# A change to a kernel

A Trainium2 kernel in Tile for eight cores. Each change is traced through the code before it is run; then its result is given, and at the end why.

## The inputs

From the reference program:

~~~python
D_MODEL = 2048
BATCH = 1
SEQ = 256
DEPTH = 1
HEAD_DIM = 128
N_HEADS = D_MODEL // HEAD_DIM
H_A = N_HEADS // 2
H_B = N_HEADS - H_A
D_A = H_A * HEAD_DIM
D_B = H_B * HEAD_DIM
D_PROJ = 3 * D_A + 3 * D_B + H_B
DILATED_PATTERNS = ((128, 1), (512, 4), (2048, 16))
NUM_BUCKETS = 32
MAX_DISTANCE = 2048
FOX_BLOCK = 128
D_FF = ((8 * D_MODEL // 3 + 127) // 128) * 128
RMS_EPS = 1e-6
NEG_INF = -1e30
ATTN_SCALE = HEAD_DIM ** -0.5
kernel_name = "hybrid_dilated_fox_macaron"
_drawn_inputs = setup_float32
def setup_float32(seed: int = 0) -> dict:
    key = jax.random.key(0)
    ks = jax.random.split(key, 17)
    f32 = jnp.float32
    def gain(k, shape):
        return (1.0 + 0.02 * jax.random.normal(k, shape)).astype(f32)
    x = jax.random.normal(ks[0], (BATCH, SEQ, D_MODEL), f32)
    ffn1_norm = gain(ks[1], (DEPTH, D_MODEL))
    ffn1_w_in = jax.random.normal(ks[2], (DEPTH, D_MODEL, 2 * D_FF), f32) * D_MODEL ** -0.5
    ffn1_w_out = jax.random.normal(ks[3], (DEPTH, D_FF, D_MODEL), f32) * D_FF ** -0.5
    mix_norm = gain(ks[4], (DEPTH, D_MODEL))
    w_in = jax.random.normal(ks[5], (DEPTH, D_MODEL, D_PROJ), f32) * D_MODEL ** -0.5
    q_norm_a = gain(ks[6], (DEPTH, HEAD_DIM))
    k_norm_a = gain(ks[7], (DEPTH, HEAD_DIM))
    q_norm_b = gain(ks[8], (DEPTH, HEAD_DIM))
    k_norm_b = gain(ks[9], (DEPTH, HEAD_DIM))
    forget_bias = (jnp.linspace(1.0, 4.0, H_B, dtype=f32)[None, :]
                   + 0.1 * jax.random.normal(ks[10], (DEPTH, H_B), f32))
    rel_bias_table = 0.5 * jax.random.normal(ks[11], (NUM_BUCKETS, H_A), f32)
    w_out = jax.random.normal(ks[12], (DEPTH, D_A + D_B, D_MODEL), f32) * (D_A + D_B) ** -0.5
    ffn2_norm = gain(ks[13], (DEPTH, D_MODEL))
    ffn2_w_in = jax.random.normal(ks[14], (DEPTH, D_MODEL, 2 * D_FF), f32) * D_MODEL ** -0.5
    ffn2_w_out = jax.random.normal(ks[15], (DEPTH, D_FF, D_MODEL), f32) * D_FF ** -0.5
    return {"x": x, "ffn1_norm": ffn1_norm, "ffn1_w_in": ffn1_w_in, "ffn1_w_out": ffn1_w_out,
            "mix_norm": mix_norm, "w_in": w_in, "q_norm_a": q_norm_a, "k_norm_a": k_norm_a,
            "q_norm_b": q_norm_b, "k_norm_b": k_norm_b, "forget_bias": forget_bias,
            "rel_bias_table": rel_bias_table, "w_out": w_out, "ffn2_norm": ffn2_norm,
            "ffn2_w_in": ffn2_w_in, "ffn2_w_out": ffn2_w_out}
def setup_float32(seed=0):
    import zlib
    import numpy as np
    out = dict(_drawn_inputs(seed))
    spreads = {}
    factors = {'ffn1_norm': 6.069,
     'mix_norm': 6.224,
     'q_norm_a': 8.0,
     'k_norm_a': 8.0,
     'q_norm_b': 8.0,
     'k_norm_b': 8.0,
     'ffn2_norm': 7.337}
    for name, (base, spread) in spreads.items():
        noise = np.random.default_rng([zlib.crc32(name.encode()), seed]).standard_normal(out[name].shape)
        drawn = base * np.exp(spread * noise) if base else spread * noise
        out[name] = __import__('jax').numpy.asarray(drawn.astype(out[name].dtype))
    for name, factor in factors.items():
        out[name] = (out[name] * factor).astype(out[name].dtype)
    return out
def setup_inputs():
    return {k: jnp.asarray(v).astype(jnp.bfloat16) for k, v in setup_float32(0).items()}
~~~

## The kernel

This version passes the check below.

~~~python
import math
import ml_dtypes
import numpy as np
import concourse.bass as bass
from concourse import mybir
BF = mybir.dt.bfloat16
FH = mybir.dt.float16
F32 = mybir.dt.float32
ACT = mybir.ActivationFunctionType
ALU = mybir.AluOpType
AX = mybir.AxisListType
D = 2048
FF = 5504
FS = FF // 8
EPS = 1e-6
NEG = -1e30
SCALE = 128 ** -0.5
SC = 1.0 / 32.0
GROUPS = [list(range(8))]
def input_shard_spec():
    return {}
def _bucket_table():
    d = np.arange(256)
    x = np.log(np.maximum(d.astype(np.float32), np.float32(1.0)) / np.float32(16)) / np.float32(math.log(128.0))
    large = np.minimum(16 + (x * np.float32(16)).astype(np.int32), 31)
    return np.where(d < 16, d, large)
def _consts():
    i = np.arange(128)
    c = np.eye(128, dtype=np.float32)
    tri = np.zeros((128, 256), np.float16)
    tri[:, 0:128] = i[:, None] <= i[None, :]
    tri[:, 128:256] = -1.0 * (i[:, None] > i[None, :])
    bucket = _bucket_table()
    dist = 255 - np.arange(384)
    ok = (dist >= 0) & (dist < 256)
    dd = np.clip(dist, 0, 255)
    cnt = (dd <= 128).astype(np.int64) + (dd % 4 == 0) + (dd % 16 == 0)
    live = ok & (cnt > 0)
    t = np.zeros((2, 34, 384), np.float32)
    for b in range(32):
        t[0, b] = live & (bucket[dd] == b)
    lc = np.where(live, np.log(np.maximum(cnt, 1)), NEG).astype(np.float32)
    hi = lc.astype(ml_dtypes.bfloat16).astype(np.float32)
    t[0, 32] = hi
    t[0, 33] = np.where(live, lc - hi, 0.0)
    t[1, 32] = np.where(ok, 0.0, NEG)
    flags = np.array([[0.0], [1.0]], np.float32)
    return c, tri, t.astype(ml_dtypes.bfloat16), flags
def kernel(tc, ins, outs):
    nc = tc.nc
    out = outs[0]
    cdat, ndat, tdat, fdat = _consts()
    idb_d = nc.inline_tensor(cdat.astype(ml_dtypes.bfloat16), name="idb_c")
    tri_d = nc.inline_tensor(ndat, name="tri_c")
    typ_d = nc.inline_tensor(tdat, name="typ")
    flag_d = nc.inline_tensor(fdat, name="flag_c")
    skew_d = nc.dram_tensor("skew", (2, 128 * 384 + 512), F32, kind="Internal")
    ET = mybir.EngineType
    with tc.sbuf_pool(name="wpool", bufs=1) as wp, tc.sbuf_pool(name="work", bufs=1) as wk, \
            tc.psum_pool(name="ps", bufs=1) as pp, \
            tc.manual_schedule(engines={ET.PE, ET.Activation, ET.DVE, ET.Pool, ET.SP}):
        idb = wp.tile([128, 128], BF, name="idb")
        nc.scalar.dma_start(out=idb[:], in_=idb_d[:, :])
        nc.scalar.preload_act_table_set("silu_and_others")
        def psum(dt=F32, tag="ps"):
            return pp.tile([128, 512 if dt == F32 else 1024], dt, name=tag, tag=tag, bufs=5 if tag == "ps" else 1)
        flight = []
        WINDOW = [4]
        HOLD = []
        SYNC = mybir.DependencyInfo(mybir.DependencyClass.Sync, mybir.DependencyReason.DATA)
        def hold(ins):
            HOLD[:] = [ins]
        def wload(dst, src):
            i = nc.sync.dma_start(out=dst, in_=src)
            for x in HOLD:
                tc.add_manual_dep(i.ins, x.ins.name, SYNC, reason="behind an exchange")
            HOLD.clear()
            if len(flight) >= WINDOW[0]:
                tc.add_manual_dep(i.ins, flight[-WINDOW[0]].ins.name,
                                  SYNC, reason="bound the queue")
            flight.append(i)
        def sload(dst, src):
            nc.sync.dma_start(out=dst, in_=src)
        xs = ins["x"][0]
        xf = wp.tile([128, 2, D], BF, name="xf", tag="xf")
        for h in range(2):
            for c in range(2):
                sload(xf[:, h, c * 1024:(c + 1) * 1024], xs[h * 128:(h + 1) * 128, c * 1024:(c + 1) * 1024])
        pid = nc.sync.partition_id()
        typ = pid // 4
        hp = pid % 4
        gpid = nc.gpsimd.partition_id()
        gtyp = gpid // 4
        ghp = gpid % 4
        g1r = wp.tile([16, 128], BF, name="g1r")
        nc.scalar.dma_start(out=g1r[:], in_=ins["ffn1_norm"][0].rearrange("(k p) -> k p", p=128))
        wt = wp.tile([128, 16, 2, 64], BF, name="wt")
        hid = wp.tile([128, 6, 256], BF, name="hid")
        w = wp.tile([128, 16, 2, 688], BF, name="w")
        wo = wp.tile([128, 6, D], BF, name="wo", tag="wo")
        wo2t = wp.tile([128, 4, 256], BF, name="wo2t")
        def load_win(key):
            src = ins[key][0]
            for c0, cw, ks in ((0, 256, [0, 2, 4, 8, 12, 16] if key == "ffn1_w_in" else range(0, 17, 4)), (256, 432, range(0, 17, 2))):
                for kc, nk in [(a, b - a) for a, b in zip(ks, ks[1:])]:
                    for gu in range(2):
                        wload(w[:, kc:kc + nk, gu, c0:c0 + cw],
                              src[kc * 128:(kc + nk) * 128, bass.ds(pid * FS + gu * FF + c0, cw)]
                              .rearrange("(k p) f -> p k f", p=128))
                        yield
        def load_wout(key):
            src = ins[key][0]
            for n in range(4):
                cs = slice(n * 512, (n + 1) * 512)
                for j in (0, 3):
                    nj = 3 if j == 0 else 2
                    wload(wo[:, j:j + nj, cs], src[bass.ds(pid * FS + j * 128, nj * 128), cs]
                          .rearrange("(j p) f -> p j f", p=128))
                r0 = 64 * (n // 2)
                wload(wo[r0:r0 + 48, 5, cs], src[bass.ds(pid * FS + 640, 48), cs])
        WO2 = []
        def load_wout_cols(key):
            src = ins[key][0][:, bass.ds(pid * 256, 256)].rearrange("(r q) f -> r q f", r=8)
            wo2 = wp.tile([128, 40, 256], BF, name="wo2", tag="wo")
            WO2.append(wo2)
            for r in range(8):
                wload(wo2[:, r * 5:r * 5 + 5, :], src[r, 0:640].rearrange("(j p) f -> p j f", p=128))
                yield
            for q in range(2):
                wload(wo2t[q * 64:q * 64 + 48, :, :], src[q::2, 640:688].rearrange("r p f -> p r f"))
                yield
        idh = wp.tile([128, 128], FH, name="idh")
        ihalf = wp.tile([128, 128], BF, name="ihalf")
        id2 = wp.tile([128, 128], BF, name="id2")
        epst = wp.tile([128, 1], F32, name="epst")
        onet = wp.tile([128, 1], F32, name="onet")
        onesb = wp.tile([128, 512], BF, name="onesb")
        tri = wp.tile([128, 2, 128], FH, name="tri")
        nc.vector.memset(onesb[:], 1.0)
        nc.gpsimd.memset(epst[:], EPS)
        nc.gpsimd.memset(onet[:], 1.0)
        mhalf = wp.tile([128, 2], F32, name="mhalf")
        nc.gpsimd.memset(mhalf[:], -0.5)
        def warm(n, cols=128):
            wu = psum()
            for _ in range(n):
                nc.tensor.matmul(wu[:, 0:cols], onesb[:, 0:128], onesb[:, 0:cols], start=True, stop=True)
        warm(7, 512)
        WINDOW[0] = 5
        for n, _ in enumerate(load_win("ffn1_w_in")):
            if n == 8:
                WINDOW[0] = 4
        load_wout("ffn1_w_out")
        WINDOW[0] = 5
        wq = wp.tile([128, 16, 770], BF, name="wq", tag="wq")
        wsrc = ins["w_in"][0]
        wm = wp.tile([128, 16, 256], BF, name="wm")
        def load_rest():
            for s in range(3):
                for kc in range(4):
                    wload(wq[:, kc * 4:kc * 4 + 4, s * 256:(s + 1) * 256],
                          wsrc[kc * 512:kc * 512 + 512, bass.ds(typ * 3072 + hp * 256 + s * 1024, 256)]
                          .rearrange("(k p) f -> p k f", p=128))
                    yield
            for q in range(4):
                wload(wm[:, q * 4:q * 4 + 4, :],
                      ins["w_out"][0][q * 512:(q + 1) * 512, bass.ds(pid * 256, 256)].rearrange("(k p) f -> p k f", p=128))
                yield
            yield from load_win("ffn2_w_in")
            yield from load_wout_cols("ffn2_w_out")
        LD = load_rest()
        for _ in range(4):
            next(LD)
        WINDOW[0] = 3
        LAST = {}
        rc = [wp.tile([128, 2, 8, 128], BF, name=f"rc{h}", tag=f"rc{h}") for h in range(2)]
        agm = [wp.tile([128, 8, 129], F32, name=f"agm{h}", tag=f"agm{h}") for h in range(2)]
        mxg = [wp.tile([128, 8, 256], BF, name="mxg0"), None]
        ag2 = [wp.tile([128, 8, 129], F32, name="ag20"), None]
        outs_a = [*rc, *agm, mxg[0], ag2[0]]
        keys_a = [("rc", 0, 0), ("rc", 0, 1), ("rc", 1, 0), ("rc", 1, 1), ("agm", 0), ("agm", 1), ("mxg", 0), ("ag2", 0)]
        sems = {}
        CC = [None]
        def bcast(key, dst, src):
            inc = CC[0].remote_dma_broadcast_einops(dst, src, remote_sem=sems[key], repeat="R p f -> S p R f")
            CC[0].wait_inc(sems[key], inc, acquire=[dst])
        def gather_rows(key, dst, mms, xprev, xprevg, gcol, xnew):
            sd = wk.tile([128, 129], F32, name="sd", bufs=2)
            sdh = sd[:].bitcast(FH)
            sq = wk.tile([128, 2, 128], BF, name="sqx", bufs=2)
            for fb in range(2):
                ps = psum()
                mms[fb](ps[:, 0:128])
                nc.vector.tensor_tensor(xnew[:, fb, :], ps[:, 0:128], xprev[:, fb, :], ALU.add)
                LAST["x"] = nc.scalar.activation(sq[:, fb, :], xnew[:, fb, :], ACT.Square, scale=SC * D ** -0.5)
                nc.vector.scalar_tensor_tensor(sdh[:, fb * 128:fb * 128 + 128], ps[:, 0:128], gf[:, gcol + fb:gcol + fb + 1],
                                               xprevg[:, fb, :], ALU.mult, ALU.add)
                yield
            pss = psum()
            for fb in range(2):
                nc.tensor.matmul(pss[:, 0:1], sq[:, fb, :], onesb[:, 0:1], start=(fb == 0), stop=(fb == 1))
            LAST["ss"] = nc.vector.tensor_copy(sd[:, 128:129], pss[:, 0:1])
            bcast(key, dst[:], sd[:])
            yield
        def token_scale(ag, name):
            mc = wp.tile([128, 1], F32, name="mc" + name)
            rs = wp.tile([128, 1], F32, name="rs" + name)
            nc.vector.tensor_reduce(mc[:], ag[:, :, 128:129].rearrange("p r a -> p (r a)"), AX.X, ALU.add)
            nc.vector.tensor_scalar(mc[:], mc[:], EPS * SC * SC, None, ALU.add)
            nc.gpsimd.tensor_tensor(rs[:], mc[:], mhalf[:, 0:1], ALU.pow)
            return mc, rs
        Rb = [wp.tile([128, 128], F32, name=f"Rb{h}") for h in range(2)]
        def split(dst, src, eng):
            eng.tensor_copy(dst[:, 0], src)
            eng.tensor_tensor(dst[:, 1], src, dst[:, 0], ALU.subtract)
        def split_scale(rs):
            r2 = wk.tile([128, 2, 1], BF, name="r2", bufs=2)
            split(r2, rs[:], nc.gpsimd)
            return r2
        def bcast_scale(h, r2):
            pr = psum(tag=("pv", "pk")[h])
            for i in range(2):
                nc.tensor.matmul(pr[:, 0:128], r2[:, i, :].to_broadcast([128, 128]), idb[:], start=(i == 0), stop=(i == 1))
            nc.scalar.copy(Rb[h][:], pr[:, 0:128])
        def swig2(h, dst, gate, up, n):
            R = Rb[h][0:n, :]
            nj = gate.shape[1] if len(gate.shape) == 3 else 0
            if nj:
                R = R.unsqueeze(1).to_broadcast([n, nj, 128])
            shp = [n, nj, 128] if nj else [n, 128]
            gr = wk.tile(shp, F32, name="gr", tag=f"gr{nj}", bufs=2)
            ur = wk.tile(shp, F32, name="ur", tag=f"ur{nj}", bufs=2)
            nc.vector.tensor_tensor(gr[:], gate, R, ALU.mult)
            nc.scalar.activation(gr[:], gr[:], ACT.Silu)
            nc.vector.tensor_tensor(ur[:], up, R, ALU.mult)
            nc.vector.tensor_tensor(dst, gr[:], ur[:], ALU.mult)
        def swig_g(h, dst, b0):
            swig2(h, dst, b0[:, 0:256].rearrange("p (j t) -> p j t", j=2),
                  b0[:, 256:512].rearrange("p (j t) -> p j t", j=2), 128)
        def swig_t(h, d5, d5b, bt):
            up = wk.tile([48, 128], F32, name="upt", tag="upt")
            nc.scalar.copy(up[:], bt[64:112, 0:128])
            swig2(h, d5, bt[0:48, 0:128], up[:], 48)
            nc.scalar.copy(d5b, d5)
        def in_group(g, rhs, h):
            ts = th[h]
            b0, bt = psum(), psum()
            cols = [w[:, :, 0, 512:640], w[:, :, 1, 512:640], wt[:].rearrange("p k a b -> p k (a b)")]
            for i, wv in enumerate(cols):
                o = (b0[:, 0:128], b0[:, 128:256], bt[:, 0:128])[i]
                for k in range(16):
                    nc.tensor.matmul(o, wv[:, k], rhs(k), start=(k == 0), stop=(k == 15))
                if i == 1:
                    swig2(h, hid[:, 4, ts], b0[:, 0:128], b0[:, 128:256], 128)
                if i == 2:
                    swig_t(h, hid[0:48, 5, ts], hid[64:112, 5, ts], bt)
                yield
        hT = wp.tile([128, 16, 256], FH, name="hT")
        def in_group_k(g, tss, rsx=()):
            bs = [psum() for _ in tss]
            for k in range(16):
                for i in range(4):
                    c0 = g * 256 + (i % 2) * 128
                    for b0, ts in zip(bs, tss):
                        nc.tensor.matmul(b0[:, i * 128:(i + 1) * 128], w[:, k, i // 2, c0:c0 + 128], hT[:, k, ts],
                                         start=(k == 0 and i == 0), stop=(k == 15), skip_group_check=True)
            for h, rs in enumerate(rsx):
                bcast_scale(h, rs)
            later = [lambda h=h, b0=b0, ts=ts: swig_g(h, hid[:, g * 2:g * 2 + 2, ts], b0)
                     for h, (b0, ts) in enumerate(zip(bs, tss))]
            later[0]()
            return later[1]
        def out1(h, stream=False):
            ts = th[h]
            snds = [wk.tile([128, 8, 128], BF, name="snd", tag="snd", bufs=4) for _ in range(2)]
            pss = [[psum(tag="pq"), psum(tag="pk")], [psum(tag="pv"), psum()]]
            def tails(p, last):
                for i in range(4):
                    for q in range(2):
                        c = ((q * 4 + i) * 2 + p) * 128
                        r = slice(64 * q, 64 * q + 48)
                        nc.tensor.matmul(pss[p][q][:, i * 128:(i + 1) * 128], wo[r, 5, c:c + 128], hid[r, 5, ts],
                                         start=(not last and i == 0), stop=last, skip_group_check=True)
            def evac(p, q):
                d = snds[p][:, q * 4:q * 4 + 4, :].rearrange("p s t -> p (s t)")
                nc.scalar.copy(d[:, 0:288], pss[p][q][:, 0:288])
                LAST["out"] = nc.vector.tensor_copy(d[:, 288:512], pss[p][q][:, 288:512])
            for p, q in (((0, 0), (1, 0), (0, 1), (1, 1)) if stream else ((0, 0), (0, 1), (1, 0), (1, 1))):
                late = p == 0 or stream
                if not late and q == 0:
                    tails(p, False)
                for ii in range(2):
                    for js in (range(4), range(4, 5)):
                        for i in (2 * ii, 2 * ii + 1):
                            c = ((q * 4 + i) * 2 + p) * 128
                            for j in js:
                                nc.tensor.matmul(pss[p][q][:, i * 128:(i + 1) * 128], wo[:, j, c:c + 128], hid[:, j, ts],
                                                 start=(late and i == 0 and j == 0), stop=(not late and j == 4),
                                                 skip_group_check=True)
                    if ii == 0:
                        yield
                if late and q == 1:
                    tails(p, True)
                for qq in ([q] if not late else [0, 1] if q == 1 else []):
                    evac(p, qq)
                if q == 1:
                    key = ("rc", h, p)
                    inc = CC[0].remote_dma_broadcast_einops(rc[h][:, p], snds[p][:], remote_sem=sems[key],
                                                            rearrange="R p S f -> S p R f")
                    CC[0].wait_inc(sems[key], inc, acquire=[rc[h][:, p]])
                yield
        def chain1(h):
            def mm(fb):
                def f(ps):
                    for r in range(8):
                        nc.tensor.matmul(ps, ihalf[:], rc[h][:, fb, r, :], start=(r == 0), stop=(r == 7))
                return f
            yield from gather_rows(("agm", h), agm[h], [mm(0), mm(1)], xT[:, h], xTg[:, h], 0, x1[h])
            for fb in range(2):
                nc.vector.tensor_scalar_mul(x1g[h][:, fb, :], x1[h][:, fb, :], gf[:, 2 + fb:3 + fb])
        def chain2(h):
            def mm(fb):
                def f(ps):
                    for k in range(16):
                        nc.tensor.matmul(ps, wm[:, k, fb * 128:fb * 128 + 128],
                                         mxg[h][:, k // 2, (k % 2) * 128:(k % 2) * 128 + 128],
                                         start=(k == 0), stop=(k == 15))
                return f
            yield from gather_rows(("ag2", h), ag2[h], [mm(0), mm(1)], x1[h], x1g[h], 2, x2[h])
        def drain(g):
            for _ in g:
                pass
        def go(g, n=1):
            for _ in range(n):
                next(g, None)
        x1 = [wp.tile([128, 2, 128], F32, name=f"x1{h}") for h in range(2)]
        x1g = [wp.tile([128, 2, 128], F32, name=f"x1g{h}") for h in range(2)]
        x2 = [wp.tile([128, 2, 128], F32, name=f"x2{h}") for h in range(2)]
        xT = wp.tile([128, 2, 2, 128], BF, name="xT")
        xTg = wp.tile([128, 2, 2, 128], F32, name="xTg")
        gf = wp.tile([128, 4], F32, name="gf")
        th = [slice(0, 128), slice(128, 256)]
        with tc.collective(replica_groups=GROUPS, shared_outs=[t[:] for t in outs_a], sems=len(keys_a)) as cc:
            sems.update(zip(keys_a, cc.sems))
            CC[0] = cc
            gT = wp.tile([128, 16], F32, name="gT")
            ptg = psum(BF)
            nc.tensor.transpose(ptg[:, 0:16], g1r[:], idb[0:16, 0:16])
            nc.vector.tensor_scalar_mul(gT[:], ptg[:, 0:16], SC)
            for n, (kk, h) in enumerate(((0, 0), (0, 1), (1, 0), (1, 1), (2, 0), (2, 1), (3, 0), (3, 1))):
                if True:
                    px = psum(tag=("ps", "ps", "ps", "ps", "pq", "pk", "pv", "ps")[n])
                    for k in range(4):
                        kf = kk * 4 + k
                        nc.tensor.matmul(px[:, k * 128:(k + 1) * 128], xf[:, h, kf * 128:(kf + 1) * 128], idb[:],
                                         start=True, stop=True)
                    dst = hT[:, kk * 4:kk * 4 + 4, h * 128:(h + 1) * 128]
                    if n in (0, 2, 3, 5, 7):
                        nc.vector.tensor_tensor(dst, px[:].rearrange("p (k t) -> p k t", k=4),
                                                gT[:, kk * 4:kk * 4 + 4].unsqueeze(2).to_broadcast([128, 4, 128]),
                                                ALU.mult)
                    else:
                        for k in range(4):
                            nc.scalar.activation(dst[:, k, :], px[:, k * 128:(k + 1) * 128], ACT.Copy,
                                                 scale=gT[:, kk * 4 + k:kk * 4 + k + 1])
            rsx = []
            for h in range(2):
                s2 = wk.tile([128, 2], F32, name="s2", bufs=2)
                j0 = wk.tile([128, 1024], BF, name="j0", tag="snd", bufs=4)
                j1 = wk.tile([128, 1024], BF, name="j1", tag="snd", bufs=4)
                nc.scalar.activation(j0[:], xf[:, h, 0:1024], ACT.Square, scale=SC * D ** -0.5, accum_out=s2[:, 0:1])
                nc.vector.tensor_tensor_reduce(j1[:], xf[:, h, 1024:2048], xf[:, h, 1024:2048], SC * SC / D, EPS * SC * SC,
                                               ALU.mult, ALU.add, s2[:, 1:2])
                rs = wk.tile([128, 1], F32, name="rsx", bufs=2)
                nc.gpsimd.tensor_tensor(rs[:], s2[:, 0:1], s2[:, 1:2], ALU.add)
                nc.gpsimd.tensor_tensor(rs[:], rs[:], mhalf[:, 0:1], ALU.pow)
                rsx.append(split_scale(rs))
            tys = wp.tile([34, 384], BF, name="tys")
            rel = wp.tile([34, 2], BF, name="rel")
            fb = wp.tile([128, 2], BF, name="fb")
            flag = wp.tile([128, 1], F32, name="flag")
            gsel = wp.tile([128, 4], BF, name="gsel")
            nc.gpsimd.memset(rel[:], 1.0)
            nc.gpsimd.dma_start(out=tys[:], in_=typ_d[bass.ds(gtyp, 1), :, :].rearrange("a p f -> (a p) f"))
            nc.gpsimd.dma_start(out=rel[0:32, :], in_=ins["rel_bias_table"][:, bass.ds(ghp * 2, 2)])
            nc.gpsimd.memset(wt[:, :, :, 48:64], 0.0)
            xo = wp.tile([128, 2, 256], BF, name="xo")
            for h in range(2):
                nc.gpsimd.tensor_copy(xo[:, h, :], xf[:, h, bass.ds(gpid * 256, 256)])
            gcol = wp.tile([128, 4], BF, name="gcol")
            for i, key in enumerate(("mix_norm", "ffn2_norm")):
                nc.gpsimd.dma_start(out=gcol[:, i * 2:i * 2 + 2],
                                    in_=ins[key][0, bass.ds(gpid * 256, 256)].rearrange("(b p) -> p b", p=128))
            nc.gpsimd.memset(wo2t[:], 0.0)
            hs2 = [wp.tile([128, 256], BF, name=f"hs2{h}") for h in range(2)]
            for h in range(2):
                nc.gpsimd.memset(hs2[h][:], 0.0)
            gq = wp.tile([128, 2], F32, name="gq")
            hTr = [lambda k: hT[:, k, th[0]], lambda k: hT[:, k, th[1]]]
            in_group_k(0, th, rsx)()
            nc.vector.tensor_copy(idh[:], idb[:])
            nc.vector.tensor_scalar_mul(ihalf[:], idb[:], 0.5)
            nc.vector.tensor_scalar_mul(id2[:], idb[:], 2.0)
            bias = wp.tile([128, 2, 256], F32, name="bias")
            g1B = in_group_k(1, th)
            rows = []
            for i in range(2):
                pb = psum(tag=("pq", "ps")[i])
                nc.tensor.matmul(pb[:, 0:384], rel[:, i:i + 1].to_broadcast([34, 128]), tys[:], start=True, stop=True)
                row = wk.tile([128, 384], F32, name="row", bufs=2)
                nc.vector.tensor_copy(row[:], pb[:, 0:384])
                rows.append(row)
            for q in range(2):
                for gu, eng in enumerate((nc.gpsimd, nc.gpsimd)):
                    ks = slice(q * 8, q * 8 + 8)
                    eng.tensor_copy(wt[:, ks, gu, 0:48], w[:, ks, gu, 640:688])
            nc.gpsimd.dma_start(out=flag[:], in_=flag_d[bass.ds(gtyp, 1), :].broadcast_to([128, 1]))
            nc.gpsimd.dma_start(out=tri[:].rearrange("p a b -> p (a b)"), in_=tri_d[:, :])
            nc.gpsimd.dma_start(out=fb[:], in_=ins["forget_bias"][:, bass.ds(ghp * 2, 2)].broadcast_to([128, 2]))
            for i, key in enumerate(("q_norm_a", "k_norm_a", "q_norm_b", "k_norm_b")):
                nc.gpsimd.dma_start(out=gsel[:, i:i + 1], in_=ins[key][:, :].rearrange("a p -> p a"))
            nc.vector.tensor_scalar_mul(gf[:], gcol[:], SC)
            pt = psum(BF)
            for h in range(2):
                for bb in range(2):
                    nc.tensor.transpose(pt[:, (h * 2 + bb) * 128:(h * 2 + bb + 1) * 128], xo[:, h, bb * 128:bb * 128 + 128], idb[:])
            nc.vector.tensor_copy(xT[:].rearrange("p h b t -> p (h b t)"), pt[:, 0:512])
            for bb in range(2):
                nc.vector.tensor_scalar_mul(xTg[:, :, bb, :], xT[:, :, bb, :], gf[:, bb:bb + 1])
            o1A = out1(0, True)
            o1B = out1(1)
            c1A = chain1(0)
            drain(in_group(2, hTr[0], 0))
            g1B()
            g2B = in_group(2, hTr[1], 1)
            go(o1A, 4)
            go(g2B)
            go(o1A, 2)
            for i in range(2):
                nc.gpsimd.dma_start(out=skew_d[i:i + 1, 0:128 * 384].rearrange("a (p f) -> (a p) f", p=128),
                                    in_=rows[i][:])
            drain(o1A)
            hold(LAST["out"])
            go(LD, 3)
            nc.gpsimd.dma_start(out=wq[:, :, 768:770],
                                in_=wsrc[:, bass.ds(ghp * 2 + 6144, 2)].rearrange("(k p) f -> p k f", p=128))
            go(g2B)
            go(c1A)
            drain(g2B)
            go(o1B)
            go(c1A)
            go(o1B)
            go(c1A)
            hold(LAST["ss"])
            go(LD, 5)
            nc.scalar.preload_act_table_set("natural_log_exp_and_others")
            drain(c1A)
            nc.vector.tensor_tensor(gq[:], gsel[:, 2:4], gsel[:, 0:2], ALU.subtract)
            nc.vector.scalar_tensor_tensor(gq[:], gq[:], flag[:], gsel[:, 0:2], ALU.mult, ALU.add)
            nc.vector.tensor_scalar_mul(gq[:, 0:1], gq[:, 0:1], SCALE)
            drain(o1B)
            for i in range(2):
                nc.gpsimd.dma_start(
                    out=bias[:, i, :],
                    in_=skew_d[i:i + 1, 127:127 + 128 * 383].rearrange("a (p f) -> (a p) f", p=128)[:, 0:256])
            hold(LAST["out"])
            WINDOW[0] = 4
            go(LD, 3)
            qkT = [wp.tile([128, 4, 128], FH, name=f"qkT{h}") for h in range(2)]
            vv = [wp.tile([128, 2, 128], BF, name=f"vv{h}") for h in range(2)]
            nl = [wp.tile([128, 2, 2], FH, name=f"nl{h}") for h in range(2)]
            ubs = [wp.tile([128, 1], BF, name=f"ub{h}") for h in range(2)]
            scl = {}
            pqv = {}
            def qkv(h):
                amh = agm[h][:].bitcast(FH)
                am = [amh[:, k // 2, (k % 2) * 128:(k % 2) * 128 + 128] for k in range(16)]
                scl[h] = token_scale(agm[h], f"m{h}")
                nc.vector.tensor_scalar_mul(ubs[h][:], scl[h][0][:], 128.0 * EPS)
                pq, pk, pv = [psum(tag=n) for n in ("pq", "pk", "pv")]
                pf = psum()
                pqv[h] = (pq, pk, pv, pf)
                def proj(i):
                    dst = (pq, pk)[i // 2][:, (i % 2) * 128:(i % 2) * 128 + 128]
                    for k in range(16):
                        nc.tensor.matmul(dst, wq[:, k, i * 128:(i + 1) * 128], am[k],
                                         start=(k == 0), stop=(k == 15))
                        if k % 8 == 7:
                            yield
                for i in range(4):
                    yield from proj(i)
                    if i == 1:
                        for k in range(16):
                            nc.tensor.matmul(pf[:, 0:2], am[k], wq[:, k, 768:770], start=(k == 0), stop=(k == 15))
                        yield
                for k in range(16):
                    nc.tensor.matmul(pv[:, 0:256], am[k], wq[:, k, 512:768], start=(k == 0), stop=(k == 15))
                    if k % 4 == 3:
                        yield
            def attn(h):
                pq, pk, pv, pf = pqv[h]
                sq = wk.tile([128, 512], BF, name="sqq")
                r4 = wk.tile([128, 512], F32, name="r4")
                def qk_sq(i, p, c0, cn):
                    cs = slice(i * 256 + c0, i * 256 + c0 + cn)
                    nc.scalar.activation(sq[:, cs], p[:, c0:c0 + cn], ACT.Square)
                def qk_norm(i, p, c0, cn):
                    cs = slice(i * 256 + c0, i * 256 + c0 + cn)
                    pss = psum()
                    nc.tensor.matmul(pss[:, 0:cn], onesb[:, 0:128], sq[:, cs], start=True, stop=False)
                    nc.tensor.matmul(pss[:, 0:cn], ubs[h][:].to_broadcast([128, 128]),
                                     idb[:].unsqueeze(1).to_broadcast([128, cn // 128, 128]), start=False, stop=True)
                    nc.scalar.activation(r4[:, cs], pss[:, 0:cn], ACT.Ln, scale=1.0 / 128)
                    nc.scalar.activation(r4[:, cs], r4[:, cs], ACT.Exp, scale=-0.5)
                    nc.vector.scalar_tensor_tensor(
                        qkT[h][:].rearrange("p a b -> p (a b)")[:, cs],
                        p[:, c0:c0 + cn], gq[:, i:i + 1], r4[:, cs], ALU.mult, ALU.mult)
                    yield
                qk_sq(0, pq, 0, 256)
                yield
                yield from qk_norm(0, pq, 0, 256)
                z = wk.tile([128, 2], F32, name="z")
                e = wk.tile([128, 2], F32, name="e")
                m = wk.tile([128, 2], F32, name="m")
                nc.vector.scalar_tensor_tensor(z[:], pf[:, 0:2], scl[h][1][:], fb[:], ALU.mult, ALU.add)
                nc.scalar.activation(e[:], z[:], ACT.Abs)
                nc.scalar.activation(e[:], e[:], ACT.Exp, scale=-1.0)
                nc.scalar.activation(e[:], e[:], ACT.Ln, bias=onet[:])
                nc.vector.tensor_scalar(m[:], z[:], -1.0, 0.0, ALU.mult, ALU.max)
                nc.vector.tensor_scalar(m[:], m[:], flag[:], None, ALU.mult)
                yield
                nc.vector.scalar_tensor_tensor(nl[h][:, 0, :], e[:], flag[:], m[:], ALU.mult, ALU.add)
                nc.vector.scalar_tensor_tensor(z[:], e[:], flag[:], m[:], ALU.mult, ALU.add)
                nc.vector.tensor_tensor(nl[h][:, 1, :], z[:], nl[h][:, 0, :], ALU.subtract)
                yield
                qk_sq(1, pk, 0, 256)
                yield
                yield from qk_norm(1, pk, 0, 256)
                nk = 128 * (h + 1)
                pl = psum()
                for i in range(2):
                    for kb in range(h + 1):
                        o = pl[:, i * nk + kb * 128:i * nk + kb * 128 + 128]
                        nc.tensor.matmul(o, qkT[h][:, i, :], qkT[kb][:, 2 + i, :], start=True, stop=False)
                        for a in range(2):
                            nc.tensor.matmul(o, nl[kb][:, a, i:i + 1].to_broadcast([128, 128]),
                                             tri[:, h - kb, :], start=False, stop=(a == 1))
                lg = wk.tile([128, 2, nk], F32, name="lg", tag=f"lg{h}")
                nm = wk.tile([128, 2], F32, name="nm")
                for i in range(2):
                    nc.vector.tensor_tensor_reduce(lg[:, i, :], pl[:, i * nk:(i + 1) * nk], bias[:, i, 256 - nk:256],
                                                   -1.0, 3e38, ALU.add, ALU.min, nm[:, i:i + 1])
                yield
                pr = wk.tile([128, 2, nk], BF, name="pr", tag=f"pr{h}")
                pn = wk.tile([128, 2, nk], BF, name="pn", tag=f"pn{h}")
                den = wk.tile([128, 2], F32, name="den")
                for i in range(2):
                    nc.scalar.activation(pr[:, i, :], lg[:, i, :], ACT.Exp, bias=nm[:, i:i + 1], scale=-1.0,
                                         accum_out=den[:, i:i + 1])
                for i in range(2):
                    nc.vector.reciprocal(den[:, i:i + 1], den[:, i:i + 1])
                    nc.vector.tensor_scalar_mul(pn[:, i, :], pr[:, i, :], den[:, i:i + 1])
                yield
                nc.scalar.activation(vv[h][:].rearrange("p a b -> p (a b)"), pv[:, 0:256], ACT.Copy, scale=scl[h][1][:])
                pT = wk.tile([128, 2 * nk], BF, name="pT", tag=f"pT{h}")
                for i in range(2):
                    pt2 = psum(BF)
                    for kb in range(h + 1):
                        nc.tensor.transpose(pt2[:, kb * 128:kb * 128 + 128], pn[:, i, kb * 128:(kb + 1) * 128], idb[:])
                    LAST["pT"] = (nc.vector.tensor_copy if i == 0 else nc.scalar.copy)(pT[:, i * nk:(i + 1) * nk], pt2[:, 0:nk])
                yield
                mx = wk.tile([128, 2, 128], BF, name="mx")
                for i in range(2):
                    po = psum()
                    for kb in range(h + 1):
                        o = (i * (h + 1) + kb) * 128
                        nc.tensor.matmul(po[:, 0:128], vv[kb][:, i, :], pT[:, o:o + 128], start=(kb == 0), stop=(kb == h))
                    LAST["mx"] = (nc.vector.tensor_copy if i == 0 else nc.scalar.copy)(mx[:, i, :], po[:, 0:128])
                bcast(("mxg", h), mxg[h][:], mx[:].rearrange("p a b -> p (a b)"))
                yield
            qA = qkv(0)
            c1B = chain1(1)
            atA = attn(0)
            qB = qkv(1)
            atB = attn(1)
            c2A = chain2(0)
            go(qA, 4)
            go(atA)
            go(c1B)
            go(qA)
            go(atA)
            go(qA, 2)
            go(atA)
            go(c1B)
            go(atA)
            go(qA, 2)
            go(atA)
            go(c1B)
            hold(LAST["ss"])
            go(LD, 5)
            go(qA)
            go(atA)
            go(qA, 3)
            go(atA)
            go(qB)
            go(atA)
            drain(qA)
            drain(c1B)
            go(qB, 2)
            go(atA)
            go(qB)
            go(atA)
            hold(LAST["mx"])
            go(LD, 5)
            go(atB)
            go(qB)
            go(qB, 2)
            go(atB)
            go(atB, 2)
            go(qB, 2)
            go(atB)
            go(c2A, 2)
            go(qB, 2)
            go(c2A)
            hold(LAST["ss"])
            go(LD, 16)
            go(atB)
            go(qB, 2)
            go(atB)
            go(atB)
            drain(qB)
            drain(c2A)
        hg = wp.tile([128, 6, 8, 256], BF, name="hg", tag="wq")
        mxg[1] = wp.tile([128, 8, 256], BF, name="mxg1", tag="agm0")
        ag2[1] = wp.tile([128, 8, 129], F32, name="ag21", tag="agm1")
        fin = [wp.tile([128, 8, 256], BF, name="fin0", tag="rc0"), wp.tile([128, 2, 8, 128], BF, name="fin1", tag="rc1")]
        outs_b = [hg, mxg[1], ag2[1], *fin]
        keys_b = [*[("hg", i) for i in range(6)], ("mxg", 1), ("ag2", 1), ("fin", 0), ("fin", 1), ("fin", 2)]
        with tc.collective(replica_groups=GROUPS, shared_outs=[t[:] for t in outs_b], sems=len(keys_b)) as cc:
            sems.update(zip(keys_b, cc.sems))
            CC[0] = cc
            warm(4)
            def in2(h, stream):
                a2h = ag2[h][:].bitcast(FH)
                rhs = [a2h[:, k // 2, (k % 2) * 128:(k % 2) * 128 + 128] for k in range(16)]
                gc = [[w[:, :, gu, g * 256 + a * 128:g * 256 + a * 128 + 128] for gu in range(2) for a in range(2)]
                      for g in range(2)]
                lc = [w[:, :, 0, 512:640], w[:, :, 1, 512:640], wt[:].rearrange("p k a b -> p k (a b)")]
                def one(b0, i, wv):
                    for k in range(16):
                        nc.tensor.matmul(b0[:, i * 128:(i + 1) * 128], wv[:, k], rhs[k], start=(k == 0), stop=(k == 15),
                                         skip_group_check=True)
                def done(g, b0):
                    if g < 2:
                        hs = wk.tile([128, 256], BF, name="hs", bufs=3)
                        swig_g(h, hs[:].rearrange("p (j t) -> p j t", j=2), b0)
                    else:
                        hs = hs2[h]
                        swig_t(h, hs[0:48, 128:256], hs[64:112, 128:256], bt)
                    bcast(("hg", h * 3 + g), hg[:, h * 3 + g], hs[:])
                b0 = psum()
                for i, wv in enumerate(gc[0]):
                    one(b0, i, wv)
                    if i == 0:
                        rs = split_scale(token_scale(ag2[h], f"f{h}")[1])
                    if i == 2:
                        bcast_scale(h, rs)
                    if i == 3:
                        done(0, b0)
                    yield
                b1, b2, bt = psum(), psum(), psum()
                if stream:
                    for k in range(16):
                        for b, cols in ((b1, gc[1]), (b2, lc[0:2])):
                            for i, wv in enumerate(cols):
                                nc.tensor.matmul(b[:, i * 128:(i + 1) * 128], wv[:, k], rhs[k],
                                                 start=(k == 0 and i == 0), stop=(k == 15), skip_group_check=True)
                        if k % 8 == 7:
                            for gu in range(2):
                                nc.gpsimd.tensor_copy(wt[:, k - 7:k + 1, gu, 0:48], w[:, k - 7:k + 1, gu, 640:688])
                        if k % 2 == 1 and k < 15:
                            yield
                    done(1, b1)
                    swig2(h, hs2[h][:, 0:128], b2[:, 0:128], b2[:, 128:256], 128)
                    one(bt, 0, lc[2])
                    done(2, None)
                    yield
                else:
                    for i, wv in enumerate(gc[1]):
                        one(b1, i, wv)
                        if i == 3:
                            done(1, b1)
                        yield
                    for i, wv in enumerate(lc):
                        one(*((b2, i) if i < 2 else (bt, 0)), wv)
                        if i == 1:
                            swig2(h, hs2[h][:, 0:128], b2[:, 0:128], b2[:, 128:256], 128)
                        if i == 2:
                            done(2, None)
                        yield
            def pair_tails(h):
                t = hg[64:112, h * 3 + 2].rearrange("p (a b) f -> p a b f", b=2)
                nc.vector.tensor_copy(t[:, :, 0, 128:256], t[:, :, 1, 128:256])
            x2s = [wp.tile([128, 2, 2, 128], BF, name=f"x2s{h}") for h in range(2)]
            def out2(h, c0, cn, key, dst):
                ps = psum()
                o = ps[:, 0:cn]
                for fb in range(c0 // 128, (c0 + cn) // 128):
                    for i in range(2):
                        nc.tensor.matmul(ps[:, fb * 128 - c0:fb * 128 - c0 + 128], x2s[h][:, i, fb, :], id2[:],
                                         start=(fb * 128 == c0 and i == 0), stop=False, skip_group_check=True)
                for g in range(3):
                    for r in range(8):
                        for a in range(2 if g < 2 else 1):
                            nc.tensor.matmul(o, hg[:, h * 3 + g, r, a * 128:a * 128 + 128],
                                             wo2[:, r * 5 + g * 2 + a, c0:c0 + cn], start=False, stop=False, skip_group_check=True)
                for q in range(4):
                    nc.tensor.matmul(o, hg[0:112, h * 3 + 2, 2 * q, 128:256], wo2t[0:112, q, c0:c0 + cn],
                                     start=False, stop=(q == 3), skip_group_check=True)
                res = wk.tile([128, cn], BF, name="res", tag=f"res{cn}", bufs=2)
                LAST["res"] = nc.vector.tensor_scalar_mul(res[:], o, 0.5)
                bcast(key, dst, res[:])
                return lambda late=False: store(h, c0, cn, dst, late)
            def store(h, c0, cn, dst, late):
                for q, eng in enumerate((nc.sync, nc.scalar)):
                    r = slice(q * 64, q * 64 + 64)
                    i = eng.dma_start(out=out[0, h * 128 + q * 64:h * 128 + q * 64 + 64, :]
                                  .rearrange("t (r f) -> t r f", r=8)[:, :, c0:c0 + cn], in_=dst[r])
                    if late:
                        tc.add_manual_dep(i.ins, LAST["res"].ins.name, SYNC, reason="behind an exchange")
            iA = in2(0, True)
            iB = in2(1, False)
            c2B = chain2(1)
            go(iA, 2)
            go(atB)
            nc.scalar.preload_act_table_set("silu_and_others")
            go(iA)
            go(atB)
            go(iA, 5)
            go(c2B, 2)
            go(iA)
            go(c2B)
            hold(LAST["ss"])
            drain(LD)
            wo2 = WO2[0]
            drain(iA)
            drain(c2B)
            go(iB, 4)
            pair_tails(0)
            for h in range(2):
                split(x2s[h], x2[h][:], nc.vector)
            drain(iB)
            out2(0, 0, 256, ("fin", 0), fin[0][:])()
            pair_tails(1)
            sts = [out2(1, p * 128, 128, ("fin", 1 + p), fin[1][:, p]) for p in range(2)]
            sts[0](late=True)
            sts[1]()
~~~

## The check

Each version is built for the chip and then run in the instruction-level simulator with its race detector on. The run must end, and the outputs must be finite and agree with the reference within bounds. A version can fail by a data race, a semaphore race, a deadlock, NaN or inf, wrong values, a read of memory that it has not written, or a refusal by the build. The simulator fills memory that was never written with NaN and refuses most reads of bytes that still belong to an earlier tile. Tile gives a tile its slot at its first write; tiles of one tag take their slots in the order in which the code first writes them, while other ready work may be reordered; a deadlock over slots is found when the kernel is built.

## Change 1, to the kernel above

~~~diff
--- before.py
+++ after.py
@@ -50,11 +50,12 @@
     nc = tc.nc
     out = outs[0]
     cdat, ndat, tdat, fdat = _consts()
+    flip_d = nc.inline_tensor(cdat[::-1].astype(ml_dtypes.bfloat16), name="flip_c")
     idb_d = nc.inline_tensor(cdat.astype(ml_dtypes.bfloat16), name="idb_c")
     tri_d = nc.inline_tensor(ndat, name="tri_c")
     typ_d = nc.inline_tensor(tdat, name="typ")
     flag_d = nc.inline_tensor(fdat, name="flag_c")
-    skew_d = nc.dram_tensor("skew", (2, 128 * 384 + 512), F32, kind="Internal")
+    skew_d = nc.dram_tensor("skew", (2, 384), F32, kind="Internal")
     ET = mybir.EngineType
     with tc.sbuf_pool(name="wpool", bufs=1) as wp, tc.sbuf_pool(name="work", bufs=1) as wk, \
             tc.psum_pool(name="ps", bufs=1) as pp, \
@@ -86,6 +87,7 @@
         for h in range(2):
             for c in range(2):
                 sload(xf[:, h, c * 1024:(c + 1) * 1024], xs[h * 128:(h + 1) * 128, c * 1024:(c + 1) * 1024])
+        flip = wp.tile([128, 128], BF, name="flip")
         pid = nc.sync.partition_id()
         typ = pid // 4
         hp = pid % 4
@@ -148,6 +150,8 @@
         warm(7, 512)
         WINDOW[0] = 5
         for n, _ in enumerate(load_win("ffn1_w_in")):
+            if n == 3:
+                sload(flip[:], flip_d[:, :])
             if n == 8:
                 WINDOW[0] = 4
         load_wout("ffn1_w_out")
@@ -437,8 +441,7 @@
             go(g2B)
             go(o1A, 2)
             for i in range(2):
-                nc.gpsimd.dma_start(out=skew_d[i:i + 1, 0:128 * 384].rearrange("a (p f) -> (a p) f", p=128),
-                                    in_=rows[i][:])
+                nc.gpsimd.dma_start(out=skew_d[i:i + 1, :], in_=rows[i][0:1, :])
             drain(o1A)
             hold(LAST["out"])
             go(LD, 3)
@@ -462,7 +465,7 @@
             for i in range(2):
                 nc.gpsimd.dma_start(
                     out=bias[:, i, :],
-                    in_=skew_d[i:i + 1, 127:127 + 128 * 383].rearrange("a (p f) -> (a p) f", p=128)[:, 0:256])
+                    in_=bass.AP(skew_d, i * 384, [[1, 128], [1, 256]]))
             hold(LAST["out"])
             WINDOW[0] = 4
             go(LD, 3)
@@ -541,7 +544,7 @@
                 for i in range(2):
                     for kb in range(h + 1):
                         o = pl[:, i * nk + kb * 128:i * nk + kb * 128 + 128]
-                        nc.tensor.matmul(o, qkT[h][:, i, :], qkT[kb][:, 2 + i, :], start=True, stop=False)
+                        nc.tensor.matmul(o, qkT[h][:, i, ::-1], qkT[kb][:, 2 + i, :], start=True, stop=False)
                         for a in range(2):
                             nc.tensor.matmul(o, nl[kb][:, a, i:i + 1].to_broadcast([128, 128]),
                                              tri[:, h - kb, :], start=False, stop=(a == 1))
@@ -564,9 +567,10 @@
                 nc.scalar.activation(vv[h][:].rearrange("p a b -> p (a b)"), pv[:, 0:256], ACT.Copy, scale=scl[h][1][:])
                 pT = wk.tile([128, 2 * nk], BF, name="pT", tag=f"pT{h}")
                 for i in range(2):
-                    pt2 = psum(BF)
+                    pt2 = psum()
                     for kb in range(h + 1):
-                        nc.tensor.transpose(pt2[:, kb * 128:kb * 128 + 128], pn[:, i, kb * 128:(kb + 1) * 128], idb[:])
+                        nc.tensor.matmul(pt2[:, kb * 128:kb * 128 + 128], pn[:, i, kb * 128:(kb + 1) * 128], flip[:],
+                                         start=True, stop=True)
                     LAST["pT"] = (nc.vector.tensor_copy if i == 0 else nc.scalar.copy)(pT[:, i * nk:(i + 1) * nk], pt2[:, 0:nk])
                 yield
                 mx = wk.tile([128, 2, 128], BF, name="mx")
~~~

### Trace

1. The diff, hunk by hunk.
   - `flip_d`: a new inline DRAM constant, `cdat[::-1]` in BF, 128x128. `skew_d` shrinks from (2, 49664) to (2, 384) F32.
   - `flip`: a new `wp` tile [128,128] BF, its own tag, 256 bytes per partition.
   - `sload(flip[:], flip_d[:, :])` at n == 3 of the first weight loop, on the SP queue.
   - The skew write becomes `skew_d[i:i + 1, :]` from `rows[i][0:1, :]`.
   - The bias read becomes `bass.AP(skew_d, i * 384, [[1, 128], [1, 256]])`.
   - The logits' stationary operand becomes `qkT[h][:, i, ::-1]`.
   - `pt2 = psum()` replaces `psum(BF)`, and a matmul against `flip` replaces the transpose.

2. Who writes `flip` before it is read? `cdat` is `np.eye(128)`, so `cdat[::-1]` holds 1 at (q, 127-q). The load fills all 128 partitions and 128 columns. `load_win("ffn1_w_in")` yields 5*2 + 8*2 = 26 times, so n reaches 3 exactly once. The first reader is in `attn(0)`, far later, and reads the same tile, so Tile's RAW tracking gives it a wait. `sload` does not append to `flight`, so the window arithmetic of `wload` is the same. The load has no data to wait for. Closed.

3. Does the space hold? The large `wp` entries are `w` 44032, `wq`/`hg` 24640, `wo` 24576, `xf`, `wm`, `hT` 8192 each, the two `rc` 8192, the two `agm` 8256, `mxg0` 4096, `ag20` 4128, `wt` 4096, `hid` 3072, and `x1`, `x1g`, `x2` 6144. Those sum to 155808. The remaining `wp` tiles (`bias` 2048, `qkT` 2048, `xTg` 2048, `x2s` 2048, `wo2t` 2048, `onesb`, `xT`, `xo`, `Rb`, `hs2`, `vv`, 1024 each, identities 1024, `tys` 768, `g1r` 256, `tri` 512, and small ones at 32 bytes) add 19712, giving 175520. `wk`: `snd` 8192, `gr`/`ur` 6144, `row` 3072, `lg` 3072, `pr`, `pn`, `pT` 1536 each, `r4` 2048, `hs` 1536, `res` 1536, `sd` 1088, `sqx` and `sqq` 1024 each, `mx` and `upt` 512 each, small ones 352; total 34720. The sum is 210240, and with `flip` 210496. The Trainium skill's SBUF page gives about 208 KiB usable. About 2,300 bytes remain. It fits.

4. Is one row of `rows[i]` enough? It is produced by `rel[:, i:i + 1].to_broadcast([34, 128])` against `tys`, so the stationary operand has the same column 128 times and all 128 output partitions are equal. Partition 0 carries the whole 384-value row, and `tensor_copy(row[:], pb[:, 0:384])` wrote it. Source and destination are both [1, 384]. Closed.

5. Bias indices. Before, element (p, f) read 127 + 383p + f = 384p + (127 - p + f), i.e. row value 127 - p + f. Now it reads p + f. Replacing p by 127 - p in the old form gives p + f, so new partition p holds query 127 - p. First trip i=0: p=0, f=0 reads 0; middle p=64, f=100 reads 164; last p=127, f=255 reads 382. For i=1 the last is 384 + 382 = 766, below 768. No overrun, and every address was written by the two stores.

6. Is the read ordered after the store? Both go through `nc.gpsimd.dma_start`, and the DMA page warns that queue order is no completion order, so a semaphore is needed. The hand-built pattern names the same `skew_d` tensor, offset 384i, spanning 384i..384i+382, which overlaps the store of row i. Tile tracks RAW by access history on the tensor, hence the wait. Source rows overlap one another, but the DMA page permits a source to repeat; only destinations must not. The last dim is contiguous. Closed.

7. Is `qkT[h][:, i, ::-1]` legal? The partition dim is untouched; the free dim becomes step -1, count 128, starting at element 127 of the slice. The TensorE page gives Fast Weight Load a column step range of -1,023 to 1,024, so -1 is a legal weight read. FP16 at a 2-byte aligned start meets the alignment rule. Bytes stay inside slice i, all written by `qk_norm(0, pq, 0, 256)`. Whether the slicing syntax accepts a negative step lies in the builder, which is not printed. Result: output partition m is query 127 - m.

8. Do the other terms in `pl` agree with the reversed rows? The forget matmuls use `nl[kb][:, a, i:i+1].to_broadcast([128, 128])` as stationary, identical columns, so they add the same row to every partition: for key n, sum over k of nl[k]*tri[k, n]. No query index is involved, so no flip is owed. The moving operand `qkT[kb][:, 2 + i, :]` keeps keys in order. Within the key blocks that are computed, causality and dilation come only through `bias`. With h=0 the slice is `bias[:, i, 128:256]`: partition p, key j reads row p + 128 + j, distance 255 - p - 128 - j = (127 - p) - j. That is query 127 - p minus key j, correct. With h=1, key f: 255 - p - f = 128 + (127 - p) - f, correct too.

9. Softmax: `nm`, `den`, `pr`, `pn` are all per partition, so a row permutation passes through. `scl[h][1]` is applied to `vv`, indexed by key and not flipped. `gq`, `r4` act on `qkT` before the flip, by head dim and column. No stray query-indexed factor remains.

10. Undoing the flip: the matmul gives pt2[k, m] = sum over q of pn[q, k]*flip[q, m] = pn[127 - m, k], which is query m. So `pT` is in natural order, and `mx`, `mxg` and `x1` in `chain2` line up. For h=1, kb=0 fills columns 0-127 and kb=1 columns 128-255; each has `start=True, stop=True`. The second clears the bank's bits but not its data, and nothing accumulates onto kb=0 afterwards. Products with a single 1 are exact, and zeros multiply finite values, so rounding to BF is lossless.

11. PSUM: `psum()` and `psum(BF)` share tag "ps", bufs=5, each 2 KiB. The order of first writes is unchanged, so the slots are taken in the same order as before; 5 + pq + pk + pv = 8 banks. Output is fp32, which TensorE may write; VectorE and ScalarE read it into BF SBUF. Tile's waits cover the evacuation. Closed.

12. Weighing: no race, no unwritten read and no index error is found. The riskiest new access is the overlapping read `bass.AP(skew_d, i * 384, [[1, 128], [1, 256]])`, closed by the store `skew_d[i:i + 1, :]` naming the same tensor, with maximum index 766. The remaining doubt is builder acceptance of the negative stride. The forecast is a pass, with a build refusal the likeliest alternative.

Verdict before the run: it passes the check (chance of passing: 80 in 100).

### Result

The version was refused by the build.

~~~text
AssertionError: matmul: the stationary operand (lhsT) lowers to [[512, 128], [-1, 128]], whose free dimension has a negative step; the compiler back end reads the stationary operand back to front, so lhsT cannot be reversed (the compiler back end: "RHS AP cannot have negative stride")
~~~

## Trying a fix

The message says that the stationary operand lowers to `[[512, 128], [-1, 128]]`. The 512 is the partition row of `qkT[h]`, 4 * 128 elements, and the -1 comes from `qkT[h][:, i, ::-1]`, the line that the change set in the logits matmul. The build takes no reversed stationary operand, so step 7 was wrong to call the step legal. A repair must put query 127 - m in column m of the stationary tile and leave the read at step +1. `qk_norm` is the place: its last VectorE instruction writes each query head from columns whose square sums and `ubs` term are already in token order, so reversing only that output leaves those terms alone. Reversing `am` earlier would also require reversing the `idb` operand of the `ubs` matmul. No other printed stationary operand is reversed.

~~~diff
--- before.py
+++ after.py
@@ -516,7 +516,11 @@
                     nc.scalar.activation(r4[:, cs], pss[:, 0:cn], ACT.Ln, scale=1.0 / 128)
                     nc.scalar.activation(r4[:, cs], r4[:, cs], ACT.Exp, scale=-0.5)
-                    nc.vector.scalar_tensor_tensor(
-                        qkT[h][:].rearrange("p a b -> p (a b)")[:, cs],
-                        p[:, c0:c0 + cn], gq[:, i:i + 1], r4[:, cs], ALU.mult, ALU.mult)
+                    for a in range(cn // 128):
+                        s0 = c0 + a * 128
+                        hd = i * 2 + s0 // 128
+                        nc.vector.scalar_tensor_tensor(
+                            qkT[h][:, hd, ::-1] if i == 0 else qkT[h][:, hd, :],
+                            p[:, s0:s0 + 128], gq[:, i:i + 1], r4[:, i * 256 + s0:i * 256 + s0 + 128],
+                            ALU.mult, ALU.mult)
                     yield
                 qk_sq(0, pq, 0, 256)
@@ -545,5 +549,5 @@
                     for kb in range(h + 1):
                         o = pl[:, i * nk + kb * 128:i * nk + kb * 128 + 128]
-                        nc.tensor.matmul(o, qkT[h][:, i, ::-1], qkT[kb][:, 2 + i, :], start=True, stop=False)
+                        nc.tensor.matmul(o, qkT[h][:, i, :], qkT[kb][:, 2 + i, :], start=True, stop=False)
                         for a in range(2):
                             nc.tensor.matmul(o, nl[kb][:, a, i:i + 1].to_broadcast([128, 128]),
~~~

The stationary read is contiguous again, and slots 0 and 1 of `qkT[h]` hold their queries reversed, which is what `bias` and `flip` expect. Slots 2 and 3 keep key order. Each head has its own instruction, all 512 columns are written once, and no tile is added. The new risk is a VectorE output with step -1; the Trainium skill's VectorE page lists step ±1 among its mode conditions. A fault in the simulator run, hidden by the build refusal, is the other risk. Chance of passing: 83 in 100.

The patched version passed the check.

The run confirms that the build accepts a VectorE output with step -1 and that the reversed queries match `bias` and `flip` within the bounds; the patched version was not run on a chip. The patch cures the fault and keeps the whole change. Where each `qk_norm` call wrote `qkT[h]` with one VectorE instruction, it now uses two. Reversing that instruction's inputs, `p` and `r4`, per head is another possible place. Neither hunk was run alone.

## Why change 1 failed

The deciding rule comes from the message, which quotes the compiler back end: a matmul's stationary operand, its second argument, may not have a negative step in its free dimension. Before the change the logits matmul read `qkT[h][:, i, :]` forwards, and so the assertion had nothing to object to. The build stops at this operand, before any run.

On a chip. The build refuses this version, so no program exists and nothing reaches a chip.

The trace in hindsight. Step 7 went wrong. It singled out `qkT[h][:, i, ::-1]`, then said "so -1 is a legal weight read". The range it used, -1,023 to 1,024, is the TensorE page's condition for Fast Weight Load, not a statement that a reversed stationary operand is accepted, and the message decides the build. Step 7 also reduced the open point to whether the slicing syntax takes a negative step; the refusal came from a matmul operand check.

No line of the kernel states that check. What the code did show is that no stationary operand in the passing kernel has a negative step, so this was a new kind of operand and deserved more doubt.

Step 3's 1536 is the sum of `pr0` and `pr1` (512 + 1024), likewise for `pn` and `pT`, and is right. The index sums in steps 5 and 8 (382, 766, 127 - p) recount correctly and, like the un-flip in step 10, are borne out by the patched version's pass. Step 12 named refusal of the stride as the likeliest alternative.

To carry over. When a change reverses a matmul operand with `::-1`, check whether it is the stationary one (`lhsT`): the build refuses a negative free step there. A step range given for Fast Weight Load does not make it legal.
